# A change to a kernel

A Trainium2 kernel in Tile for eight cores. Each change is traced through the code before it is run; then its result is given, and at the end why.

## The inputs

From the reference program:

~~~python
D_MODEL = 1024
BATCH = 1
SEQ = 128
DEPTH = 2
DEC_BATCH = 1
DEC_SEQ = 512
PAST_LEN = 128
GRID_W = 64
POOL_WINDOWS = (2, 4, 8, 16)
POOL_GROUPS = 4
POOL_CH = D_MODEL // 16
POOL_WIDTH = POOL_GROUPS * POOL_CH
FNET_HEADS = 4
FNET_CH = D_MODEL // 16
FNET_WIDTH = FNET_HEADS * FNET_CH
ATTN_HEADS = 4
QK_DIM = D_MODEL // 16
V_DIM = 2 * QK_DIM
Q_WIDTH = ATTN_HEADS * 2 * QK_DIM
ATTN_WIDTH = ATTN_HEADS * V_DIM
IN_WIDTH = POOL_WIDTH + FNET_WIDTH + 2 * Q_WIDTH + ATTN_WIDTH
MIX_WIDTH = POOL_WIDTH + FNET_WIDTH + ATTN_WIDTH
IN_SPLITS = (POOL_WIDTH, POOL_WIDTH + FNET_WIDTH, POOL_WIDTH + FNET_WIDTH + Q_WIDTH, POOL_WIDTH + FNET_WIDTH + 2 * Q_WIDTH)
D_FF = 2816
N_MOD = 9
ROPE_BASE = 10000.0
ROPE_AXIS_DIM = QK_DIM // 2
Q_BLOCK = 128
ATTN_SCALE = QK_DIM ** -0.5
EPS = 1e-6
kernel_name = 'hybrid_pool_fourier_diffattn_prefix_step'
_drawn_inputs = setup_float32
def setup_float32(seed: int = 0) -> dict:
    key = jax.random.key(0)
    ks = jax.random.split(key, 25)
    def nrm(i, shape, s):
        return jax.random.normal(ks[i], shape, jnp.float32) * s
    return {
        'x_prompt': nrm(0, (BATCH, SEQ, D_MODEL), 1.0),
        'x_sample': nrm(1, (DEC_BATCH, DEC_SEQ, D_MODEL), 1.0),
        'cache_k': nrm(2, (DEC_BATCH, DEPTH, PAST_LEN, ATTN_HEADS, 2 * QK_DIM), 1.0),
        'cache_v': nrm(3, (DEC_BATCH, DEPTH, PAST_LEN, ATTN_HEADS, V_DIM), 1.0),
        'c': nrm(4, (DEC_BATCH, D_MODEL), 1.0),
        'c_ctx': nrm(5, (D_MODEL,), 1.0),
        'norm_g': 1.0 + nrm(6, (DEPTH, 3, D_MODEL), 0.1),
        'ada_w': nrm(7, (DEPTH, D_MODEL, N_MOD * D_MODEL), 0.5 * D_MODEL ** -0.5),
        'ada_b': nrm(8, (DEPTH, N_MOD * D_MODEL), 0.02),
        'ffn1_wi': nrm(9, (DEPTH, D_MODEL, 2 * D_FF), D_MODEL ** -0.5),
        'ffn1_wo': nrm(10, (DEPTH, D_FF, D_MODEL), D_FF ** -0.5),
        'ffn2_wi': nrm(11, (DEPTH, D_MODEL, 2 * D_FF), D_MODEL ** -0.5),
        'ffn2_wo': nrm(12, (DEPTH, D_FF, D_MODEL), D_FF ** -0.5),
        'w_in': nrm(13, (DEPTH, D_MODEL, IN_WIDTH), D_MODEL ** -0.5),
        'w_out': nrm(14, (DEPTH, MIX_WIDTH, D_MODEL), MIX_WIDTH ** -0.5),
        'q_norm_g': 1.0 + nrm(15, (DEPTH, QK_DIM), 0.1),
        'k_norm_g': 1.0 + nrm(16, (DEPTH, QK_DIM), 0.1),
        'lam_q1': nrm(17, (DEPTH, QK_DIM), 0.1),
        'lam_k1': nrm(18, (DEPTH, QK_DIM), 0.1),
        'lam_q2': nrm(19, (DEPTH, QK_DIM), 0.1),
        'lam_k2': nrm(20, (DEPTH, QK_DIM), 0.1),
        'attn_out_g': 1.0 + nrm(21, (DEPTH, V_DIM), 0.1),
        'pool_w': nrm(22, (DEPTH, POOL_GROUPS, POOL_CH, POOL_CH), POOL_CH ** -0.5),
        'pool_scale': 1.0 + nrm(23, (DEPTH, POOL_WIDTH), 0.1),
        'fnet_w': nrm(24, (DEPTH, FNET_HEADS, FNET_CH, FNET_CH), FNET_CH ** -0.5),
    }
def setup_float32(seed=0):
    import zlib
    import numpy as np
    out = dict(_drawn_inputs(seed))
    spreads = {}
    factors = {'q_norm_g': 5.733,
     'lam_q1': 8.0,
     'lam_k1': 7.757,
     'lam_q2': 2.868,
     'lam_k2': 8.0,
     'attn_out_g': 2.683,
     'pool_scale': 2.994}
    for name, (base, spread) in spreads.items():
        noise = np.random.default_rng([zlib.crc32(name.encode()), seed]).standard_normal(out[name].shape)
        drawn = base * np.exp(spread * noise) if base else spread * noise
        out[name] = jnp.asarray(drawn.astype(out[name].dtype))
    for name, factor in factors.items():
        out[name] = (out[name] * factor).astype(out[name].dtype)
    return out
def setup_inputs():
    return {k: jnp.asarray(v).astype(jnp.bfloat16) for k, v in setup_float32(0).items()}
~~~

## The kernel

This version passes the check below. Parts that the changes do not touch are left out, as marked.

~~~python
import math
import numpy as np
import ml_dtypes
import concourse.bass as bass
from concourse import mybir
from concourse.kernels.custom_comms.mesh import tile_mesh_allgather_device, tile_mesh_alltoall_device
BF = mybir.dt.bfloat16
F32 = mybir.dt.float32
ALU = mybir.AluOpType
ACTF = mybir.ActivationFunctionType
AX = mybir.AxisListType
GROUPS = [list(range(8))]
ALL = ("core_a", "core_b", "hbm")
D = 1024
FF = 2816
FC = FF // 8
EPS = 1e-6
SCALE = 64 ** -0.5
LAM_INIT = [0.8 - 0.6 * math.exp(-0.3 * l) for l in range(2)]
P_, S0, S1 = 0, 1, 2
STREAMS = [(512, 128, 1, 0), (0, 256, 2, 1), (256, 256, 2, 1)]
FT = [(0, 128), (128, 128), (256, 96)]
ADA = [(0, 16), (16, 48), (48, 72)]
def input_shard_spec():
    return {
        "x_prompt": (None, None, ALL),
        "x_sample": (None, None, ALL),
        "cache_k": (None, None, None, ("core_a", "core_b"), None),
        "cache_v": (None, None, None, ("core_a", "core_b"), None),
        "c": (None, ALL),
        "c_ctx": (ALL,),
# ... lines 32 to 37 left out
def _bf(a):
    return np.ascontiguousarray(np.asarray(a, dtype=np.float32).astype(ml_dtypes.bfloat16))
def _tables():
    inv = 1.0 / (10000.0 ** (np.arange(0, 32, 2, dtype=np.float64) / 32))
# ... lines 42 to 46 left out
    cos = np.tile(np.cos(ang), (2, 1))
    sin = np.tile(np.sin(ang), (2, 1))
# ... lines 49 to 54 left out
    def pool(L, w):
        i = np.arange(L)
        lo, hi = np.clip(i - w // 2, 0, L), np.clip(i + w // 2, 0, L)
        m = np.zeros((L, L))
        for a in range(L):
            m[a, lo[a]:hi[a]] = 1.0 / (hi[a] - lo[a])
        return m - np.eye(L)
    def dft(L):
        a = 2 * np.pi * (np.outer(np.arange(L), np.arange(L)) % L) / L
        return np.cos(a) / math.sqrt(L), np.sin(a) / math.sqrt(L)
    c64, s64 = dft(64)
    big = np.zeros((8, 128, 4, 1024))
    small = np.zeros((8, 128, 256))
    ac = np.zeros((8, 64, 128))
    for r in range(8):
        for L in (512, 128):
            if r < 4:
                m1, m2 = pool(L, (2, 4, 8, 16)[r]), np.zeros((L, L))
            else:
                m1, m2 = dft(L)
            both = np.concatenate([m1.T, m2.T], axis=1)
            if L == 512:
                big[r] = both.reshape(4, 128, 1024).transpose(1, 0, 2)
# ... lines 78 to 92 left out
    blk[64:, 1] = 1.0
    return dict(cos=_bf(cos), sin=_bf(sin), rotT=_bf(rot.T), big=_bf(big), small=_bf(small), ac=_bf(ac),
                mask=mask, sel=sel, blk=_bf(blk), ident=_bf(np.eye(128)))
def kernel(tc, ins, outs):
    nc = tc.nc
    V, S, P, T, SY = nc.vector, nc.scalar, nc.gpsimd, nc.tensor, nc.sync
    con = {k: nc.inline_tensor(v, name="tab_" + k) for k, v in _tables().items()}
    pid = nc.partition_id()
    ET = mybir.EngineType
    from contextlib import ExitStack
    with ExitStack() as es:
# ... lines 104 to 106 left out
        py = es.enter_context(tc.psum_pool(name="py", bufs=2))
        pm = es.enter_context(tc.psum_pool(name="pm", bufs=2))
        es.enter_context(tc.manual_schedule(engines={ET.PE, ET.Activation, ET.DVE, ET.SP, ET.Pool}))
        def wt(shape, name, dt=BF):
            return wp.tile(shape, dt, name=name)
        def at(shape, name, dt=BF, bufs=None):
            return ap.tile(shape, dt, name=name) if bufs is None else ap.tile(shape, dt, name=name, bufs=bufs)
        def zt():
            return pz.tile([128, 2, 512], F32, name="zt")
        def yt(shape=(128, 512), dt=F32):
            return py.tile(list(shape), dt, name="yt")
        def mt(shape=(128, 512), dt=F32):
            return pm.tile(list(shape), dt, name="mt")
        def bcast(dst, src, pattern, stream):
            tile_mesh_allgather_device(tc, dst, src, pattern, replica_groups=GROUPS, stream=stream)
        last = [None]
        def mm(*a, **k):
            last[0] = T.matmul(*a, **k)
        def spin(k, ps=None):
            ps = mt() if ps is None else ps
            for _ in range(k):
                T.matmul(ps[:], junk[:, 0:128], junk[:], start=True, stop=True)
        def small_load(out, in_):
            S.dma_start(out=out, in_=in_)
        def load(out, in_, gate=None):
            d = SY.dma_start(out=out, in_=in_)
            g = last[0] if gate is None else gate
            if g is not None and gate is not False:
                tc.add_manual_dep(d.ins, g.ins.name,
                                  mybir.DependencyInfo(mybir.DependencyClass.Sync, mybir.DependencyReason.DATA),
                                  reason="load order")
# ... lines 138 to 143 left out
        S.dma_start(out=cond_raw[:, 0:1], in_=ins["c_ctx"][:].rearrange("(p o) -> p o", o=1))
        S.dma_start(out=cond_raw[:, 1:2], in_=ins["c"][:, :].rearrange("o p -> p o"))
        adas = [[None] * 3 for _ in range(2)]
        def load_ada(l, g, gate=None):
            a, b = ADA[g]
            adas[l][g] = wp.tile([128, (b - a) * 128], BF, name=f"ada{g}")
            load(adas[l][g][:], ins["ada_w"][l, :, a * 128:b * 128], gate)
# ... lines 151 to 161 left out
        wi, wo = {}, {}
        def load_wi(l, which, j, gate=None):
            if j == 0:
                wi[l, which] = wt([128, 8, 2, FC], f"wi{which}")
            src = ins[f"ffn{which}_wi"]
            load(wi[l, which][:, :, j, :], src[l, :, bass.ds(pid * FC + j * FF, FC)].rearrange("(k p) f -> p k f", p=128),
                 gate)
        def load_wo(l, which, gate=None):
            o = wt([128, 3, D], f"wo{which}")
            so = ins[f"ffn{which}_wo"]
            load(o[:, 0:2, :], so[l, 0:256, :].rearrange("(k p) f -> p k f", p=128), gate)
            load(o[0:96, 2, :], so[l, 256:352, :], gate)
            wo[l, which] = o
# ... lines 175 to 184 left out
        ownm = [wt([128, 9, 2], f"ownm{l}", F32) for l in range(2)]
# ... lines 186 to 188 left out
        adrc = {}
        def ada_mm(l, g):
            a, b = ADA[g]
            n = (b - a) * 2
            ps = mt((128, n))
            for i in range(b - a):
                mm(ps[:, 2 * i:2 * i + 2], adas[l][g][:, i * 128:(i + 1) * 128], cond[:], start=True, stop=True)
            part = at([128, n], f"adpart{g}", F32, bufs=1)
            r = V.tensor_copy(part[:], ps[:])
            rc = at([128, 8, n], f"adrecv{g}", F32, bufs=1)
            bcast(rc[:], part[:], "R p f -> S p R f", "ada")
            adrc[l, g] = rc
            return r
        def ada_post(l, g):
            a, b = ADA[g]
            rc = adrc[l, g]
            mv = mods[l][:, a:b, :]
            r = V.tensor_reduce(mv.rearrange("p g c -> p (g c)"), rc[:].rearrange("p r f -> p f r"), axis=AX.X, op=ALU.add)
            V.tensor_tensor(mv, mv, adab[l][:, a:b].unsqueeze(2).to_broadcast([128, b - a, 2]), op=ALU.add)
            m0, m1 = a // 8, b // 8
            V.tensor_copy(ownm[l][:, m0:m1, :].unsqueeze(2),
                          mv.rearrange("p (m k) c -> p m k c", k=8)[:, :, bass.ds(pid, 1), :])
            for s in range(3):
                if m0 <= 3 * s + 1 < m1:
                    V.scalar_tensor_tensor(gmod[l][:, s, :], ownm[l][:, 3 * s + 1, :], 1.0,
                                           vec[:, 3 * l + s:3 * l + s + 1].to_broadcast([128, 2]), op0=ALU.add, op1=ALU.mult)
                if s != 1 and m0 <= 3 * s + 2 < m1:
                    V.tensor_scalar(ownm[l][:, 3 * s + 2, :], ownm[l][:, 3 * s + 2, :], 0.25, None, op0=ALU.mult)
            return r
        xT = wt([128, 640], "xT", F32)
        HO = [2, 0, 0]
        hT = [wt([128, 8, HO[i] + n + 2 * t], f"hT{i}") for i, (_, n, t, _c) in enumerate(STREAMS)]
        yrecv = [wt([128, 8, n], f"yrecv{i}") for i, (_, n, t, _c) in enumerate(STREAMS)]
        msgs, sqs = [None] * 3, [None] * 3
        def norm_sq(ci):
            c0, n, t, c = STREAMS[ci]
            msgs[ci] = at([128, n + 2 * t], f"msg{ci}", bufs=1)
            sqs[ci] = at([128, n], f"sq{ci}", bufs=1)
            S.activation(sqs[ci][:], xT[:, c0:c0 + n], ACTF.Square)
        def norm_msg(l, s, ci):
            c0, n, t, c = STREAMS[ci]
            return V.tensor_scalar(msgs[ci][:, 0:n], xT[:, c0:c0 + n], gmod[l][:, s, c:c + 1], None, op0=ALU.mult)
        def norm_ss(ci):
            c0, n, t, c = STREAMS[ci]
            ps = mt((128, t))
            for i in range(t):
                mm(ps[:, i:i + 1], sqs[ci][:, i * 128:(i + 1) * 128], ones[:], start=True, stop=True)
            hl = msgs[ci][:, n:n + 2 * t].rearrange("p (t j) -> p t j", j=2)
            V.tensor_copy(hl[:, :, 0], ps[:])
            V.tensor_tensor(hl[:, :, 1], ps[:], hl[:, :, 0], op=ALU.subtract)
        def norm_send(l, s, ci):
            if ci == P_:
                V.tensor_copy(hT[P_][:, :, 0:2], mods[l][:, 24 * s:24 * s + 8, :])
            bcast(hT[ci][:, :, HO[ci]:], msgs[ci][:], "R p f -> S p R f", f"h{ci}")
        def norm_a(l, s, ci):
            norm_sq(ci)
            norm_msg(l, s, ci)
        def norm_b(l, s, ci):
            norm_ss(ci)
            norm_send(l, s, ci)
        def newton(out, x, shape):
            I32 = mybir.dt.int32
            sh, a = at(shape, "nw_s", I32), at(shape, "nw_a", F32)
            V.tensor_scalar(sh[:], x[:].bitcast(I32), 1, None, op0=ALU.logical_shift_right)
            V.tensor_scalar(out[:].bitcast(I32), sh[:], -1, 0x5F3759DF, op0=ALU.mult, op1=ALU.add)
            for _ in range(2):
                V.scalar_tensor_tensor(a[:], out[:], -0.5, out[:], op0=ALU.mult, op1=ALU.mult)
                V.tensor_tensor(a[:], a[:], x[:], op=ALU.mult)
                V.scalar_tensor_tensor(out[:], a[:], 1.5, out[:], op0=ALU.add, op1=ALU.mult)
        def rstd_a(ci, dve=False, mix=False):
            _, n, t, _c = STREAMS[ci]
            ss = at([128, t], f"ss{ci}", F32)
            V.tensor_reduce(ss[:], hT[ci][:, :, HO[ci] + n:].rearrange("p r (t j) -> p t r j", j=2), axis=AX.XY,
                                op=ALU.add)
            V.tensor_scalar(ss[:], ss[:], 1.0 / D, EPS, op0=ALU.mult, op1=ALU.add)
            rb = at([128, t], f"rb{ci}")
            rs = at([128, t], f"rs{ci}", F32)
# ... lines 266 to 268 left out
            else:
                P.tensor_tensor(rb[:], ss[:], neghalf[:, 0:t], op=ALU.pow)
                if mix:
                    P.tensor_tensor(rs[:], ss[:], neghalf[:, 0:t], op=ALU.pow)
            return rs, rb
        def rstd_b(ci, rb, width):
            _, n, t, _c = STREAMS[ci]
            ps = mt((128, n))
            for i in range(t):
                mm(ps[:, i * 128:(i + 1) * 128], rb[:, i:i + 1].to_broadcast([128, 128]), ident[:], start=True, stop=True)
            rT = at([128, width], f"rT{ci}", bufs=1)
            S.activation(rT[:, 0:n], ps[:], ACTF.Copy)
            return rT
        cbs = {}
        def ffn(l, s, ci, first=False):
            c0, n, t, c = STREAMS[ci]
            which = 1 if s == 0 else 2
            w = wi[l, which]
            h = hT[ci]
            pr = ci == P_
            off = HO[ci]
            if pr:
                cbs[l, s] = wt([128, 3, 2, 2], f"cb{which}", F32)
            cb = cbs[l, s]
            _, rb = rstd_a(ci, first)
            rT = None
            gs, pend = [], []
            def wi_mm(z, j, f):
                f0, fm = FT[f]
                for k in range(8):
                    mm(z[0:fm, j, 0:off + n], w[:, k, j, f0:f0 + fm], h[:, k, 0:off + n], start=k == 0, stop=k == 7)
            def consume(f, z):
                f0, fm = FT[f]
                if pr:
                    V.tensor_copy(cb[0:fm, f, :, :], z[0:fm, :, 0:2])
                tt = at([128, 2, n], f"tt{ci}", bufs=3 if pr else 2)
                V.tensor_tensor(tt[0:fm], z[0:fm, :, off:off + n], rT[0:fm, 0:n].unsqueeze(1).to_broadcast([fm, 2, n]),
                                op=ALU.mult)
                g = at([128, n], f"g{ci}_{f}", bufs=1)
                nb = 3 if pr else 2
                x0, th = at([128, n], f"x0{ci}", F32, bufs=nb), at([128, n], f"th{ci}", F32, bufs=nb)
                S.activation(x0[0:fm], tt[0:fm, 0, :], ACTF.Identity, bias=cb[0:fm, f, 0, c:c + 1])
                S.activation(th[0:fm], x0[0:fm], ACTF.Tanh, scale=0.5)
                def gate():
                    V.scalar_tensor_tensor(x0[0:fm], th[0:fm], 1.0, x0[0:fm], op0=ALU.add, op1=ALU.mult)
                    V.scalar_tensor_tensor(g[0:fm], tt[0:fm, 1, :], cb[0:fm, f, 1, c:c + 1], x0[0:fm], op0=ALU.add,
                                           op1=ALU.mult)
                gs.append(g)
                pend.append(gate)
            if pr:
                for f in range(3):
                    z = yt()[:, 0:260].rearrange("p (j f) -> p j f", j=2)
                    for j in range(2):
                        wi_mm(z, j, f)
                    if f == 1:
                        rT = rstd_b(ci, rb, n)
                        consume(0, prev)
                        consume(1, z)
                        pend[0]()
# ... lines 328 to 348 left out
            snd = ap.tile([128, 8, n], BF, name=f"snd{ci}", tag=f"snd{ci}", bufs=1)
# ... lines 350 to 354 left out
            def yb(b, f):
                f0, fm = FT[f]
                for i in range(nd):
                    d = b * nd + i
                    mm(banks[b][:, i * n:(i + 1) * n], wo[l, which][0:fm, f, d * 128:(d + 1) * 128], gs[f][0:fm, :],
                       start=f == 0 and i == 0, stop=f == 2 and i == nd - 1)
            for b in range(len(banks)):
                yb(b, 0)
            if pr:
                yield
            for b in range(len(banks)):
                yb(b, 1)
            yield
            sv = [snd[:, b * nd:(b + 1) * nd, :].rearrange("p d f -> p (d f)") for b in range(len(banks))]
            if not pr:
                yb(2, 2)
                yb(3, 2)
                S.activation(snd[:, 4:8, :].rearrange("p d f -> p (d f)"), zy[:].rearrange("p a b -> p (a b)"), ACTF.Copy)
            yb(0, 2)
            S.activation(sv[0], banks[0], ACTF.Copy)
            yb(1, 2)
            V.tensor_copy(sv[1], banks[1])
            tile_mesh_alltoall_device(tc, yrecv[ci][:], snd[:], "R p S f -> S p R f", replica_groups=GROUPS, stream=f"h{ci}")
            yield
        fin = [wt([128, n], f"fin{i}") for i, (_, n, t, _c) in enumerate(STREAMS)]
        def residual(l, s, ci, y):
            c0, n, t, c = STREAMS[ci]
            dst = fin[ci][:] if l == 1 and s == 2 else xT[:, c0:c0 + n]
            V.scalar_tensor_tensor(dst, y, ownm[l][:, 3 * s + 2, c:c + 1], xT[:, c0:c0 + n], op0=ALU.mult, op1=ALU.add)
        def recv(l, s, ci):
            c0, n, t, c = STREAMS[ci]
            r = yrecv[ci]
            i = V.tensor_tensor(r[:, 0:4, :], r[:, 0:4, :], r[:, 4:8, :], op=ALU.add)
            V.tensor_tensor(r[:, 0:2, :], r[:, 0:2, :], r[:, 2:4, :], op=ALU.add)
            u1 = at([128, n], f"u1_{ci}", F32, bufs=1)
            V.tensor_tensor(u1[:], r[:, 0, :], r[:, 1, :], op=ALU.add)
            residual(l, s, ci, u1[:])
            return i
        def final(ci):
            c0, n, t, c = STREAMS[ci]
            tm = at([128, t, 128], f"tm{ci}", bufs=1)
            ps = mt((128, t, 128), BF)
            for i in range(t):
                T.transpose(ps[:, i, :], fin[ci][:, i * 128:(i + 1) * 128], ident[:])
            V.tensor_copy(tm[:], ps[:])
            full = ap.tile([128, t, 8, 128], BF, name=f"full{ci}", tag=f"snd{ci}", bufs=1)
            bcast(full[:], tm[:], "R p t f -> S p t R f", f"h{ci}")
            fv = full[:].rearrange("p t r f -> p t (r f)")
            if ci == P_:
                SY.dma_start(out=outs[0][0, :, :], in_=fv[:, 0, :])
            else:
                SY.dma_start(out=outs[1][0, c0:c0 + n, :].rearrange("(t p) f -> p t f", p=128), in_=fv)
        wqk, wvu, wuo, woo, kraw, vraw, polw, fnew, pscl = {}, {}, {}, {}, {}, {}, {}, {}, {}
        def load_win(l):
            a = wt([128, 8, 2, 128], "wqk_")
            b = wt([128, 8, 192], "wvu_")
            win = ins["w_in"]
            def cols(first, n, scale, sh=0):
                base = ((pid >> 1) & 3) * scale + first if sh else pid * scale + first
                return win[l, :, bass.ds(base, n)].rearrange("(k p) f -> p k f", p=128)
            load(a[:, :, 1, :], cols(1024, 128, 128, 1))
            load(a[:, :, 0, :], cols(512, 128, 128, 1))
            load(b[:, :, 0:128], cols(1536, 128, 128, 1))
            load(b[:, :, 128:192], cols(0, 64, 64))
            wqk[l], wvu[l] = a, b
        def load_small(l):
            kraw[l] = wt([128, 128], "kraw_")
            vraw[l] = wt([128, 128], "vraw_")
            small_load(kraw[l][:], ins["cache_k"][0, l, :, 0, :])
            small_load(vraw[l][:], ins["cache_v"][0, l, :, 0, :])
            polw[l] = wt([64, 64], "polw_")
            fnew[l] = wt([64, 64], "fnew_")
            pscl[l] = wt([64, 1], "pscl_")
            small_load(polw[l][:], ins["pool_w"][l, bass.ds(pid & 3, 1), :, :].rearrange("o c d -> (o c) d"))
            small_load(fnew[l][:], ins["fnet_w"][l, bass.ds(pid & 3, 1), :, :].rearrange("o c d -> (o c) d"))
            small_load(pscl[l][:], ins["pool_scale"][l, bass.ds((pid & 3) * 64, 64)].rearrange("(p o) -> p o", o=1))
        def load_wout(l):
            u = wt([64, 8, 128], "wuo_")
            o = wt([128, 4, 128], "woo_")
            load(u[:], ins["w_out"][l, 0:512, :].rearrange("(k p) f -> p k f", p=64))
            load(o[:], ins["w_out"][l, 512:1024, :].rearrange("(k p) f -> p k f", p=128))
            wuo[l], woo[l] = u, o
        cosT, sinT = wt([128, 512], "cosT"), wt([128, 512], "sinT")
        rotT, blk = wt([128, 128], "rotT"), wt([128, 2], "blk")
        big, small = wt([128, 4, 1024], "big"), wt([128, 256], "small")
        ac = wt([64, 128], "ac")
        mask, sel = wt([64, 2], "mask", F32), wt([128, 2], "sel", F32)
        lamv = wt([128, 4, 2, 64], "lamv")
        def own(name):
            c = con[name]
            if len(c.shape) == 3:
                return c[bass.ds(pid, 1), :, :].rearrange("o p f -> (o p) f")
            return c[bass.ds(pid, 1), :, :, :].rearrange("o p t f -> (o p) t f")
        def load_tabs():
            small_load(rotT[:], con["rotT"][:, :])
            small_load(blk[:], con["blk"][:, :])
            small_load(ac[:], own("ac"))
            small_load(mask[:], own("mask"))
            small_load(sel[:], own("sel"))
            small_load(small[:], own("small"))
        def load_lam():
            for j, nm in enumerate(("lam_q1", "lam_k1", "lam_q2", "lam_k2")):
                small_load(lamv[:, j, :, :], ins[nm][:, :].partition_broadcast(128))
        lp = wt([128, 2, 2, 64], "lp", F32)
        lame = wt([128, 2, 2], "lame", F32)
        neglam = wt([128, 2], "neglam", F32)
        def prep_lam_a():
            for j in range(2):
                V.tensor_tensor(lp[:, j, :, :], lamv[:, 2 * j, :, :], lamv[:, 2 * j + 1, :, :], op=ALU.mult)
            V.tensor_reduce(lame[:], lp[:], axis=AX.X, op=ALU.add)
        def prep_lam_b():
            S.activation(lame[:], lame[:], ACTF.Exp)
            for l in range(2):
                V.scalar_tensor_tensor(neglam[:, l:l + 1], lame[:, 1, l:l + 1], -LAM_INIT[l], lame[:, 0, l:l + 1],
                                       op0=ALU.add, op1=ALU.subtract)
        coskq = wt([128, 2, 384], "coskq")
        sinkq = wt([128, 2, 384], "sinkq")
        half = pid & 1
        def prep_sin():
            for ci in range(2):
                S.activation(sinkq[:, ci, 0:256], sinT[:, ci * 256:ci * 256 + 256], ACTF.Copy)
                S.activation(sinkq[:, ci, 256:384], sinT[:, bass.ds(half * 128 + ci * 256, 128)], ACTF.Copy)
        mixc = {}
        def prep_mix(l):
            kT = wt([128, 640], "kT_")
            vv = wt([128, 5, 192], "vv_")
# ... lines 481 to 485 left out
            wsel = wt([64, 64], "wsel_")
            V.tensor_scalar(wsel[:], polw[l][:], mask[:, 0:1], None, op0=ALU.mult)
            V.scalar_tensor_tensor(wsel[:], fnew[l][:], mask[:, 1:2], wsel[:], op0=ALU.mult, op1=ALU.add)
            sc = wt([64, 1], "sc_", F32)
            V.scalar_tensor_tensor(sc[:], pscl[l][:], mask[:, 0:1], mask[:, 1:2], op0=ALU.mult, op1=ALU.add)
            sbf = wt([128, 8, 2], "sbf_")
            V.tensor_copy(sbf[:], mods[l][:, 24:32, :])
            rk, rq = wt([128, 128], "rk_"), wt([128, 128], "rq_")
            S.activation(rk[:], rotT[:], ACTF.Copy, scale=kg)
            S.activation(rq[:], rotT[:], ACTF.Copy, scale=qg[:])
            S.activation(vv[:, 0, 0:128], vraw[l][:], ACTF.Copy)
            mixc[l] = dict(kT=kT, vv=vv, qg=qg, kg=kg, rk=rk, rq=rq, og=og, sc=sc, wsel=wsel, sbf=sbf)
        def prep_mix_pe(l):
            mc = mixc[l]
            tp = mt((128, 128), BF)
            T.transpose(tp[:], kraw[l][:], ident[:])
            S.activation(mc["kT"][:, 0:128], tp[:], ACTF.Copy)
            ps = mt((128, 64))
            mm(ps[:], ac[:], mc["wsel"][:], start=True, stop=True)
            mc["ast"] = wt([128, 64], "ast_")
            S.activation(mc["ast"][:], ps[:], ACTF.Copy)
        def prep_cos(l):
            mc = mixc[l]
            for ci in range(2):
                S.activation(coskq[:, ci, 0:256], cosT[:, ci * 256:ci * 256 + 256], ACTF.Copy, scale=mc["kg"])
                S.activation(coskq[:, ci, 256:384], cosT[:, bass.ds(half * 128 + ci * 256, 128)], ACTF.Copy,
                             scale=mc["qg"][:])
        def prep_cvu(l):
            cvu = wt([128, 2, 192], "cvu_", F32)
            ps = mt((128, 2, 192))
            for c in range(2):
                for k in range(8):
                    mm(ps[:, c, :], mixc[l]["sbf"][:, k, c:c + 1].to_broadcast([128, 128]), wvu[l][:, k, :], start=k == 0,
                       stop=k == 7)
            S.activation(cvu[:], ps[:], ACTF.Copy)
            mixc[l]["cvu"] = cvu
        qTs = {}
        def mix_in(l, ci):
# ... lines 524 to 536 left out
            if not pr:
                hq = ap.tile([128, 8, 128], BF, name="hq", tag=f"snd{ci}", bufs=1)
# ... lines 539 to 609 left out
        def umix(l, pr):
            mc = mixc[l]
            n = 128 if pr else 512
            ps = yt()
            for j in range(2):
                if pr:
                    mm(ps[j * 64:j * 64 + 64, 0:128], mc["vP"][:, 128:192], small[:, j * 128:(j + 1) * 128], start=True,
                       stop=True)
                else:
                    for i in range(4):
                        mm(ps[j * 64:j * 64 + 64, :], mc["vv"][:, 1 + i, 128:192], big[:, i, j * 512:(j + 1) * 512],
                           start=i == 0, stop=i == 3)
            st = at([128, n], f"ust{n}", bufs=1)
            S.activation(st[:], ps[:, 0:n], ACTF.Copy)
            yield
            ps = yt()
            mm(ps[0:64, 0:n], mc["ast"][:], st[:], start=True, stop=True)
            um = at([64, n], f"um{n}", bufs=1)
            S.activation(um[:], ps[0:64, 0:n], ACTF.Copy, scale=mc["sc"][:])
            bcast(urecv[:, :, 512:640] if pr else urecv[:, :, 0:512], um[:], "R p f -> S p R f", "mu")
            yield
# ... lines 631 to 685 left out
        def newcache(l):
            mc = mixc[l]
            tp = mt((128, 128), BF)
            T.transpose(tp[:], mc["kP"][:], ident[:])
            kv = at([128, 128], "kv", bufs=1)
            V.tensor_scalar(kv[:], tp[:], sel[:, 0:1], None, op0=ALU.mult)
            V.scalar_tensor_tensor(kv[:], mc["vP"][:, 0:128], sel[:, 1:2], kv[:], op0=ALU.mult, op1=ALU.add)
            kr = wt([128, 8, 128], f"kvrecv{l}")
            bcast(kr[:], kv[:], "R p f -> S p R f", "kv")
            return kr
        def store_cache(l, kr):
            v = kr[:].rearrange("p (h s) f -> p h s f", s=2)
            SY.dma_start(out=outs[2][0, l, :, :, :], in_=v[:, :, 0, :])
            SY.dma_start(out=outs[3][0, l, :, :, :], in_=v[:, :, 1, :])
        def mix_out(l, ci):
            c0, n, t, c = STREAMS[ci]
            y = yt()
            for r in range(8):
                mm(y[:, 0:n], wuo[l][:, r, :], urecv[:, r, c0:c0 + n], start=r == 0, stop=False)
            yield
            q0 = {P_: 256, S0: 0, S1: 128}[ci]
            for h in range(4):
                mm(y[:, 0:n].rearrange("p (s j) -> p s j", s=2), woo[l][:, h, :], orecv[:, 2 * h:2 * h + 2, q0:q0 + n // 2],
                   start=False, stop=h == 3)
            residual(l, 1, ci, y[:, 0:n])
            yield
        def drive(gen, hooks):
            for i, _ in enumerate(gen):
                for f in hooks.get(i, ()):
                    f()
        def nx(g):
            return lambda: next(g, None)
        def L(f, *a):
            return lambda: f(*a)
        def run(g):
            for _ in g:
                pass
        def xpose(t):
            tp = mt((128, 128), BF)
            T.transpose(tp[:], xs_raw[:, t, :] if t < 4 else xp_raw[:], ident[:])
            V.tensor_copy(xT[:, t * 128:(t + 1) * 128], tp[:])
        xpose(4)
        tp = mt((128, 6), BF)
# ... lines 729 to 732 left out
        V.tensor_copy(adab[0][:], tp[:])
        norm_sq(P_)
        g0 = ada_mm(0, 0)
        load_wi(0, 1, 0, g0)
        norm_ss(P_)
        for t in range(4):
            xpose(t)
        norm_sq(S0)
        norm_sq(S1)
        ada_post(0, 0)
        g1 = norm_msg(0, 0, P_)
        norm_send(0, 0, P_)
        load_wi(0, 1, 1, g1)
        norm_msg(0, 0, S0)
        norm_ss(S0)
        norm_send(0, 0, S0)
        norm_msg(0, 0, S1)
        norm_ss(S1)
        norm_send(0, 0, S1)
        def load_vecs():
            for j, nm in enumerate(("q_norm_g", "k_norm_g")):
                for hlf in range(2):
                    small_load(vec_raw[6 + 2 * j:8 + 2 * j, hlf * 64:hlf * 64 + 64], ins[nm][:, :])
            small_load(vec_raw[10:12, :], ins["attn_out_g"][:, :])
            small_load(adab_raw[1][:], ins["ada_b"][1, :].rearrange("(g p) -> g p", p=128))
        def prep_vec():
            tp = mt((128, 12), BF)
            T.transpose(tp[:], vec_raw[:], ident[0:12, 0:12])
            V.tensor_copy(vec[:, 6:12], tp[:, 6:12])
            tp = mt((128, 72), BF)
            T.transpose(tp[:], adab_raw[1][:], ident[0:72, 0:72])
            V.tensor_copy(adab[1][:], tp[:])
        def load_rope():
            load(cosT[:], con["cos"][:, :])
            load(sinT[:], con["sin"][:, :])
        def load_big():
            load(big[:], own("big"))
        spin(4)
        f0 = ffn(0, 0, P_, True)
        next(f0)
        load_wo(0, 1)
        next(f0)
        load_ada(0, 1)
        next(f0)
        load_vecs()
        load_tabs()
        run(f0)
        drive(ffn(0, 0, S0), {
            0: [L(ada_mm, 0, 1), L(load_win, 0), L(load_small, 0)],
            2: [L(ada_post, 0, 1)],
            3: [L(recv, 0, 0, P_), L(norm_a, 0, 1, P_), load_rope],
            5: [L(norm_b, 0, 1, P_), prep_vec, L(load_ada, 0, 2)],
            6: [L(prep_mix, 0)],
            7: [],
        })
        mps = [None, None]
        for l in range(2):
            mp = mix_in(l, P_) if l == 0 else mps[1]
            up = umix(l, True)
            m0, m1 = mix_in(l, S0), mix_in(l, S1)
            ap_, a0, a1 = attend(l, 256, 64, True), attend(l, 0, 128, False), attend(l, 128, 128, False)
            us = umix(l, False)
            xP, x0, x1 = (mix_out(l, ci) for ci in range(3))
            fp = ffn(l, 2, P_)
            if l == 0:
                drive(ffn(0, 0, S1), {
                    0: [nx(mp), L(prep_mix_pe, 0), load_big],
                    1: [L(recv, 0, 0, S0), L(norm_a, 0, 1, S0), L(prep_cvu, 0), load_lam],
                    2: [nx(mp), L(load_wi, 0, 2, 0), prep_sin],
                    3: [L(ada_mm, 0, 2)],
                    4: [L(norm_b, 0, 1, S0), nx(mp), L(load_wi, 0, 2, 1)],
                    5: [nx(mp), nx(up), L(ada_post, 0, 2)],
                    6: [prep_lam_a, L(load_wout, 0), L(load_ada, 1, 0)],
                    7: [nx(m0), nx(up), prep_lam_b],
                })
            else:
                drive(ffn(1, 0, S1), {
                    0: [nx(ap_), nx(ap_)],
                    1: [L(recv, 1, 0, S0), L(norm_a, 1, 1, S0)],
                    2: [nx(ap_)],
                    3: [nx(ap_)],
                    4: [L(norm_b, 1, 1, S0), nx(ap_)],
                    5: [nx(ap_)],
                    6: [nx(ap_)],
                    7: [nx(m0)],
                })
            if l == 1:
                run(xP)
                norm_a(1, 2, P_)
            next(m0)
            if l == 1:
                norm_b(1, 2, P_)
            else:
                next(ap_)
                next(ap_)
            r = recv(l, 0, S1)
            norm_a(l, 1, S1)
            if l == 0:
                load_wo(0, 2, r)
                prep_cos(0)
            next(m0)
            norm_b(l, 1, S1)
            next(m0)
            if l == 1:
                next(fp)
                next(fp)
            else:
                next(ap_)
            next(m0)
            if l == 0:
                next(ap_)
            next(m0)
            if l == 1:
                next(fp)
            else:
                next(ap_)
                next(ap_)
                next(ap_)
            next(m1)
            next(m1)
            next(m1)
            next(m1)
            if l == 0:
                run(xP)
                norm_a(0, 2, P_)
            next(us)
            next(m1)
            next(us)
            next(m1)
            if l == 0:
                norm_b(0, 2, P_)
            next(a0)
            next(a0)
            next(a1)
            next(a1)
            if l == 0:
                next(fp)
                next(fp)
                next(fp)
            next(a0)
            next(a1)
            run(fp)
            next(a0)
            next(a0)
            next(a1)
            next(a1)
            next(x0)
            next(a0)
            next(a0)
            next(a1)
            next(a1)
            next(x0)
            norm_a(l, 2, S0)
            next(x1)
            norm_b(l, 2, S0)
            next(x1)
            norm_a(l, 2, S1)
            spin(2)
            norm_b(l, 2, S1)
            kr = [None]
            def cache(l=l, kr=kr):
                kr[0] = newcache(l)
            def put_cache(l=l, kr=kr):
                store_cache(l, kr[0])
            if l == 0:
                load_wi(1, 1, 0)
                drive(ffn(0, 2, S0), {
                    0: [L(ada_mm, 1, 0)],
                    1: [L(recv, 0, 2, P_), L(load_wi, 1, 1, 1)],
                    2: [L(ada_post, 1, 0), L(norm_a, 1, 0, P_), L(load_wo, 1, 1), L(load_ada, 1, 1)],
                    3: [L(norm_b, 1, 0, P_)],
                    4: [cache, L(load_win, 1), L(load_small, 1)],
                    6: [put_cache],
                    7: [L(load_ada, 1, 2)],
                })
                drive(ffn(1, 0, P_), {0: [L(ada_mm, 1, 1), L(load_wout, 1)]})
                drive(ffn(0, 2, S1), {
                    0: [L(ada_post, 1, 1)],
                    1: [L(recv, 0, 2, S0), L(norm_a, 1, 0, S0)],
                    3: [L(recv, 1, 0, P_), L(norm_a, 1, 1, P_)],
                    4: [L(norm_b, 1, 0, S0), L(prep_mix, 1)],
                    5: [L(norm_b, 1, 1, P_), L(prep_mix_pe, 1)],
                    6: [L(ada_mm, 1, 2), L(prep_cos, 1)],
                    7: [L(prep_cvu, 1)],
                })
                load_wi(1, 2, 0)
                mp = mps[1] = mix_in(1, P_)
                up = umix(1, True)
                drive(ffn(1, 0, S0), {
                    0: [nx(mp)],
                    1: [L(recv, 0, 2, S1), L(norm_a, 1, 0, S1), L(load_wi, 1, 2, 1)],
                    2: [nx(mp)],
                    3: [nx(mp), L(load_wo, 1, 2)],
                    4: [L(norm_b, 1, 0, S1), nx(mp), nx(up)],
                    5: [nx(up)],
                    6: [L(ada_post, 1, 2)],
                })
            else:
                drive(ffn(1, 2, S0), {
                    0: [cache],
                    1: [L(recv, 1, 2, P_)],
                    3: [L(final, P_)],
                    5: [put_cache],
                })
                drive(ffn(1, 2, S1), {
                    1: [L(recv, 1, 2, S0)],
                    3: [L(final, S0)],
                })
                recv(1, 2, S1)
                final(S1)
~~~

## The check

Each version is built for the chip and then run in the instruction-level simulator with its race detector on. The run must end, and the outputs must be finite and agree with the reference within bounds. A version can fail by a data race, a semaphore race, a deadlock, NaN or inf, wrong values, a read of memory that it has not written, or a refusal by the build. The simulator fills memory that was never written with NaN and refuses most reads of bytes that still belong to an earlier tile. Tile gives a tile its slot at its first write; tiles of one tag take their slots in the order in which the code first writes them, while other ready work may be reordered; a deadlock over slots is found when the kernel is built.

## Change 1, to the kernel above

~~~diff
--- before.py
+++ after.py
@@ -3,7 +3,7 @@
 import ml_dtypes
 import concourse.bass as bass
 from concourse import mybir
-from concourse.kernels.custom_comms.mesh import tile_mesh_allgather_device, tile_mesh_alltoall_device
+from concourse.kernels.custom_comms.mesh import tile_mesh_allgather_device, tile_mesh_alltoall_device, tile_mesh_einops_device
 BF = mybir.dt.bfloat16
 F32 = mybir.dt.float32
 ALU = mybir.AluOpType
@@ -306,7 +306,7 @@
                                 op=ALU.mult)
                 g = at([128, n], f"g{ci}_{f}", bufs=1)
                 nb = 3 if pr else 2
-                x0, th = at([128, n], f"x0{ci}", F32, bufs=nb), at([128, n], f"th{ci}", F32, bufs=nb)
+                x0, th = at([128, n], f"x0{ci}", bufs=nb), at([128, n], f"th{ci}", F32, bufs=nb)
                 S.activation(x0[0:fm], tt[0:fm, 0, :], ACTF.Identity, bias=cb[0:fm, f, 0, c:c + 1])
                 S.activation(th[0:fm], x0[0:fm], ACTF.Tanh, scale=0.5)
                 def gate():
@@ -374,16 +374,25 @@
             S.activation(sv[0], banks[0], ACTF.Copy)
             yb(1, 2)
             V.tensor_copy(sv[1], banks[1])
-            tile_mesh_alltoall_device(tc, yrecv[ci][:], snd[:], "R p S f -> S p R f", replica_groups=GROUPS, stream=f"h{ci}")
+            if summed(l, s, ci):
+                tile_mesh_einops_device(tc, yrecv[ci][:, 0, :], snd[:], reduce="R p S f -> S p f", op=ALU.add,
+                                        replica_groups=GROUPS, stream=f"h{ci}")
+            else:
+                tile_mesh_alltoall_device(tc, yrecv[ci][:], snd[:], "R p S f -> S p R f", replica_groups=GROUPS,
+                                          stream=f"h{ci}")
             yield
         fin = [wt([128, n], f"fin{i}") for i, (_, n, t, _c) in enumerate(STREAMS)]
         def residual(l, s, ci, y):
             c0, n, t, c = STREAMS[ci]
             dst = fin[ci][:] if l == 1 and s == 2 else xT[:, c0:c0 + n]
-            V.scalar_tensor_tensor(dst, y, ownm[l][:, 3 * s + 2, c:c + 1], xT[:, c0:c0 + n], op0=ALU.mult, op1=ALU.add)
+            return V.scalar_tensor_tensor(dst, y, ownm[l][:, 3 * s + 2, c:c + 1], xT[:, c0:c0 + n], op0=ALU.mult, op1=ALU.add)
+        def summed(l, s, ci):
+            return ci == P_ or (l, s) == (0, 2) or (ci == S0 and s == 2)
         def recv(l, s, ci):
             c0, n, t, c = STREAMS[ci]
             r = yrecv[ci]
+            if summed(l, s, ci):
+                return residual(l, s, ci, r[:, 0, :])
             i = V.tensor_tensor(r[:, 0:4, :], r[:, 0:4, :], r[:, 4:8, :], op=ALU.add)
             V.tensor_tensor(r[:, 0:2, :], r[:, 0:2, :], r[:, 2:4, :], op=ALU.add)
             u1 = at([128, n], f"u1_{ci}", F32, bufs=1)
@@ -418,16 +427,17 @@
             load(b[:, :, 128:192], cols(0, 64, 64))
             wqk[l], wvu[l] = a, b
         def load_small(l):
+            ld = small_load if l == 0 else load
             kraw[l] = wt([128, 128], "kraw_")
             vraw[l] = wt([128, 128], "vraw_")
-            small_load(kraw[l][:], ins["cache_k"][0, l, :, 0, :])
-            small_load(vraw[l][:], ins["cache_v"][0, l, :, 0, :])
+            ld(kraw[l][:], ins["cache_k"][0, l, :, 0, :])
+            ld(vraw[l][:], ins["cache_v"][0, l, :, 0, :])
             polw[l] = wt([64, 64], "polw_")
             fnew[l] = wt([64, 64], "fnew_")
             pscl[l] = wt([64, 1], "pscl_")
-            small_load(polw[l][:], ins["pool_w"][l, bass.ds(pid & 3, 1), :, :].rearrange("o c d -> (o c) d"))
-            small_load(fnew[l][:], ins["fnet_w"][l, bass.ds(pid & 3, 1), :, :].rearrange("o c d -> (o c) d"))
-            small_load(pscl[l][:], ins["pool_scale"][l, bass.ds((pid & 3) * 64, 64)].rearrange("(p o) -> p o", o=1))
+            ld(polw[l][:], ins["pool_w"][l, bass.ds(pid & 3, 1), :, :].rearrange("o c d -> (o c) d"))
+            ld(fnew[l][:], ins["fnet_w"][l, bass.ds(pid & 3, 1), :, :].rearrange("o c d -> (o c) d"))
+            ld(pscl[l][:], ins["pool_scale"][l, bass.ds((pid & 3) * 64, 64)].rearrange("(p o) -> p o", o=1))
         def load_wout(l):
             u = wt([64, 8, 128], "wuo_")
             o = wt([128, 4, 128], "woo_")
@@ -779,12 +789,14 @@
         run(f0)
         drive(ffn(0, 0, S0), {
             0: [L(ada_mm, 0, 1), L(load_win, 0), L(load_small, 0)],
-            2: [L(ada_post, 0, 1)],
-            3: [L(recv, 0, 0, P_), L(norm_a, 0, 1, P_), load_rope],
-            5: [L(norm_b, 0, 1, P_), prep_vec, L(load_ada, 0, 2)],
-            6: [L(prep_mix, 0)],
-            7: [],
+            3: [L(recv, 0, 0, P_), L(norm_sq, P_), L(ada_post, 0, 1), L(norm_msg, 0, 1, P_), load_rope],
+            4: [L(load_ada, 0, 2)],
+            5: [L(norm_b, 0, 1, P_)],
+            7: [prep_vec],
         })
+        def seq(g, k):
+            for _ in range(k):
+                next(g)
         mps = [None, None]
         for l in range(2):
             mp = mix_in(l, P_) if l == 0 else mps[1]
@@ -796,35 +808,31 @@
             fp = ffn(l, 2, P_)
             if l == 0:
                 drive(ffn(0, 0, S1), {
-                    0: [nx(mp), L(prep_mix_pe, 0), load_big],
-                    1: [L(recv, 0, 0, S0), L(norm_a, 0, 1, S0), L(prep_cvu, 0), load_lam],
-                    2: [nx(mp), L(load_wi, 0, 2, 0), prep_sin],
-                    3: [L(ada_mm, 0, 2)],
-                    4: [L(norm_b, 0, 1, S0), nx(mp), L(load_wi, 0, 2, 1)],
-                    5: [nx(mp), nx(up), L(ada_post, 0, 2)],
-                    6: [prep_lam_a, L(load_wout, 0), L(load_ada, 1, 0)],
-                    7: [nx(m0), nx(up), prep_lam_b],
+                    0: [L(prep_mix, 0), load_big],
+                    1: [L(recv, 0, 0, S0), L(norm_a, 0, 1, S0), load_lam, nx(mp)],
+                    2: [L(load_wi, 0, 2, 0), prep_sin],
+                    3: [L(prep_mix_pe, 0), nx(mp)],
+                    4: [L(norm_b, 0, 1, S0), L(load_wi, 0, 2, 1), L(prep_cvu, 0)],
+                    5: [nx(mp)],
+                    6: [L(load_wout, 0), L(load_ada, 1, 0), L(ada_mm, 0, 2)],
+                    7: [nx(m0), prep_lam_a, prep_lam_b],
                 })
             else:
                 drive(ffn(1, 0, S1), {
-                    0: [nx(ap_), nx(ap_)],
+                    0: [nx(mp)],
                     1: [L(recv, 1, 0, S0), L(norm_a, 1, 1, S0)],
-                    2: [nx(ap_)],
-                    3: [nx(ap_)],
-                    4: [L(norm_b, 1, 1, S0), nx(ap_)],
-                    5: [nx(ap_)],
-                    6: [nx(ap_)],
+                    2: [nx(mp)],
+                    3: [nx(mp)],
+                    4: [L(norm_b, 1, 1, S0), nx(up)],
+                    5: [nx(ap_), nx(ap_), nx(up)],
                     7: [nx(m0)],
                 })
-            if l == 1:
-                run(xP)
-                norm_a(1, 2, P_)
+            if l == 0:
+                next(mp)
             next(m0)
-            if l == 1:
-                norm_b(1, 2, P_)
-            else:
-                next(ap_)
-                next(ap_)
+            if l == 0:
+                next(up)
+            seq(ap_, 2)
             r = recv(l, 0, S1)
             norm_a(l, 1, S1)
             if l == 0:
@@ -833,42 +841,25 @@
             next(m0)
             norm_b(l, 1, S1)
             next(m0)
-            if l == 1:
-                next(fp)
-                next(fp)
-            else:
-                next(ap_)
-            next(m0)
             if l == 0:
-                next(ap_)
-            next(m0)
-            if l == 1:
-                next(fp)
-            else:
-                next(ap_)
-                next(ap_)
-                next(ap_)
-            next(m1)
-            next(m1)
-            next(m1)
-            next(m1)
-            if l == 0:
-                run(xP)
-                norm_a(0, 2, P_)
+                next(up)
+                ada_post(0, 2)
+            seq(ap_, 2)
+            seq(m0, 2)
+            run(ap_)
+            seq(m1, 2)
+            run(xP)
+            norm_a(l, 2, P_)
+            seq(m1, 2)
             next(us)
+            norm_b(l, 2, P_)
             next(m1)
             next(us)
             next(m1)
-            if l == 0:
-                norm_b(0, 2, P_)
-            next(a0)
-            next(a0)
-            next(a1)
-            next(a1)
-            if l == 0:
-                next(fp)
-                next(fp)
-                next(fp)
+            seq(fp, 2)
+            seq(a0, 2)
+            seq(a1, 2)
+            next(fp)
             next(a0)
             next(a1)
             run(fp)
@@ -898,34 +889,35 @@
                 load_wi(1, 1, 0)
                 drive(ffn(0, 2, S0), {
                     0: [L(ada_mm, 1, 0)],
-                    1: [L(recv, 0, 2, P_), L(load_wi, 1, 1, 1)],
-                    2: [L(ada_post, 1, 0), L(norm_a, 1, 0, P_), L(load_wo, 1, 1), L(load_ada, 1, 1)],
-                    3: [L(norm_b, 1, 0, P_)],
-                    4: [cache, L(load_win, 1), L(load_small, 1)],
-                    6: [put_cache],
+                    1: [L(recv, 0, 2, P_), L(load_wi, 1, 1, 1), L(norm_sq, P_), L(ada_post, 1, 0)],
+                    2: [L(load_wo, 1, 1), L(load_ada, 1, 1)],
+                    3: [L(norm_msg, 1, 0, P_)],
+                    4: [L(norm_b, 1, 0, P_)],
+                    5: [L(load_win, 1), L(load_small, 1)],
                     7: [L(load_ada, 1, 2)],
                 })
-                drive(ffn(1, 0, P_), {0: [L(ada_mm, 1, 1), L(load_wout, 1)]})
+                drive(ffn(1, 0, P_), {0: [L(load_wout, 1)], 4: [cache]})
                 drive(ffn(0, 2, S1), {
-                    0: [L(ada_post, 1, 1)],
-                    1: [L(recv, 0, 2, S0), L(norm_a, 1, 0, S0)],
-                    3: [L(recv, 1, 0, P_), L(norm_a, 1, 1, P_)],
-                    4: [L(norm_b, 1, 0, S0), L(prep_mix, 1)],
-                    5: [L(norm_b, 1, 1, P_), L(prep_mix_pe, 1)],
-                    6: [L(ada_mm, 1, 2), L(prep_cos, 1)],
-                    7: [L(prep_cvu, 1)],
+                    0: [L(ada_mm, 1, 1)],
+                    1: [],
+                    2: [],
+                    3: [L(recv, 0, 2, S0), L(norm_a, 1, 0, S0)],
+                    5: [L(recv, 1, 0, P_), L(norm_sq, P_), L(ada_post, 1, 1)],
+                    6: [L(norm_b, 1, 0, S0), put_cache],
+                    7: [L(norm_msg, 1, 1, P_)],
                 })
                 load_wi(1, 2, 0)
                 mp = mps[1] = mix_in(1, P_)
                 up = umix(1, True)
                 drive(ffn(1, 0, S0), {
-                    0: [nx(mp)],
-                    1: [L(recv, 0, 2, S1), L(norm_a, 1, 0, S1), L(load_wi, 1, 2, 1)],
-                    2: [nx(mp)],
-                    3: [nx(mp), L(load_wo, 1, 2)],
-                    4: [L(norm_b, 1, 0, S1), nx(mp), nx(up)],
-                    5: [nx(up)],
-                    6: [L(ada_post, 1, 2)],
+                    0: [L(norm_b, 1, 1, P_)],
+                    1: [L(prep_mix, 1)],
+                    2: [L(ada_mm, 1, 2)],
+                    3: [L(recv, 0, 2, S1), L(norm_a, 1, 0, S1), L(load_wi, 1, 2, 1)],
+                    4: [L(prep_mix_pe, 1)],
+                    5: [L(prep_cvu, 1), nx(mp)],
+                    6: [L(norm_b, 1, 0, S1), L(load_wo, 1, 2), L(prep_cos, 1)],
+                    7: [],
                 })
             else:
                 drive(ffn(1, 2, S0), {
~~~

### Trace

1. The hunks, in order.
   - Import: adds `tile_mesh_einops_device`.
   - `consume`: `x0{ci}` goes from F32 to BF, with the same tag and bufs.
   - `ffn` tail: for `summed` cases a reducing exchange writes `yrecv[ci][:, 0, :]`; other cases keep the all-to-all. `residual` returns its instruction, `summed` is new, and `recv` gets a short path.
   - `load_small`: layer 1 issues from `SY` through `load`.
   - `drive(ffn(0, 0, S0))`: moves `ada_post(0, 1)` to trip 3 behind `recv`, `load_ada(0, 2)` to 4 and `prep_vec` to 7; `prep_mix` leaves.
   - Both `S1` drives and the body of the layer loop: new order of `mp`, `up`, `ap_`, `xP`, `fp`, `ada_post(0, 2)`.
   - The layer 1 preparation drives: `ada_post(1, 0)`, `ada_post(1, 1)`, `ada_mm(1, 2)`, the `prep_*` calls and the cache calls move; the entry `6: [L(ada_post, 1, 2)]` is deleted.

2. The BF `x0`. `S.activation(x0[0:fm], ...)` writes it, `th` is F32 from `x0`, and `gate` multiplies in place with `scalar_tensor_tensor`. All are SBUF tiles; the tile shrinks and its tag keeps one dtype for all uses. Rounding of `x0` to bf16 adds about 2^-9 relative, the size that `g` (already BF) carries. Nothing breaks here.

3. Does the short `recv` agree with its producer? `summed(l, s, ci)` is evaluated with the same arguments on both sides: `ffn(l, s, ci)` sends and `recv(l, s, ci)` receives. For `(0,0,P_)` it is true, so `yrecv[0][:, 0, :]`, shape [128,128], is written and read. For `(0,0,S0)` the test gives `ci == P_` false, `(0,0)` not `(0,2)`, `s == 2` false, so all 8 slots arrive and are summed. `summed` is defined before any `ffn` body runs. The internals of the reducing helper are not printed and are not judged.

4. `load_small(1)` through `load`: `ld(out, in_)` matches `load(out, in_, gate=None)`, and the gate is the last matmul. These are plain loads without a cast; the Trainium skill's DMA page places those on SP or ACT. No failure follows from the printed lines.

5. The move of `ada_post(0, 1)`. Which columns does it produce? `ADA = [(0, 16), (16, 48), (48, 72)]`, and `m0, m1 = a // 8, b // 8`.
   - Group 0: m0, m1 = 0, 2, so `ownm[0][:, 0:2, :]` is written.
   - Group 1: 2, 6, so `ownm[0][:, 2:6, :]` is written, and index 2 (s = 0) is then scaled by 0.25.
   - Group 2: 6, 9, so `ownm[0][:, 6:9, :]` is written.

6. Who reads index 2? `residual(l, s, ci, y)` takes `ownm[l][:, 3 * s + 2, c:c + 1]`; with s = 0 that is index 2. Old order: trip 2 of `ffn(0, 0, S0)` ran `ada_post(0, 1)`, and trip 3 ran `recv(0, 0, P_)`. New trip 3: `L(recv, 0, 0, P_), L(norm_sq, P_), L(ada_post, 0, 1)`. `recv` comes first and, being `summed`, calls `residual` at once, reading `ownm[0][:, 2, 0:1]`.

7. Could another write precede that read? The only earlier call is `ada_post(0, 0)`, which stops at index 1. The tile is `wt([128, 9, 2], f"ownm{l}", F32)`, whose slot it already holds from that write, so the bytes of index 2 belong to `ownm0` itself but hold no value. Could the schedule turn the two round? `tc.manual_schedule` names `ET.DVE`, both instructions are on `V`, and tracing meets the read before the write, so the dependency is a write after a read. The order is as written. Lines 186 to 188 are left out; among the printed lines only `ada_post` writes `ownm`.

8. Effect: `scalar_tensor_tensor` multiplies y by the unwritten column and adds into `xT[:, 512:640]`. With the simulator's fill the column is NaN on every partition, so all of the prompt's residual stream becomes NaN. `norm_sq(P_)` squares it, `norm_msg` multiplies it, and the broadcast carries it to all cores. The later `ada_post(0, 1)` corrects only subsequent readers, such as `recv(0, 0, S0)`.

9. The same pattern in layer 1: in `ffn(0, 2, S1)` trip 5, `L(recv, 1, 0, P_)` comes before `L(ada_post, 1, 1)`, while index 2 of `ownm[1]` comes from group 1. The prompt column is unwritten there too. By contrast `recv(0, 2, P_)` ahead of `ada_post(1, 0)` reads `ownm[0]` index 8, written by `ada_post(0, 2)` earlier; that one is sound.

10. The deleted `ada_post(1, 2)`. New calls with group 2: `ada_post(0, 2)` under `if l == 0:`, and nothing for layer 1, although `ada_mm(1, 2)` still runs. `norm_a(1, 2, P_)` then reads `gmod[1][:, 2, :]`, which needs index 7 of `ownm[1]`; `norm_send(1, 2, P_)` reads `mods[1][:, 48:56, :]`; `residual(1, 2, ...)` reads index 8. No printed line writes these for layer 1. A second, independent fault of the same kind, met later.

11. Remaining places.
   - `prep_vec` at trip 7 still precedes `prep_mix(0)` at trip 0 of the next drive.
   - `ada_mm(0, 2)` at trip 6 follows `load_ada(0, 2)`, and `ada_post(0, 2)` follows it.
   - `prep_cvu(0)` now follows the second `nx(mp)`; the lines of `mix_in` that would show whether step two reads `cvu` are left out.
   - `4: [cache]` in `ffn(1, 0, P_)` needs five yields; three are printed and lines 328 to 348 are left out, so the count stays open.

12. Weighing. Step 6 is met first in the run and is certain on every schedule: the same engine reads the gate column before its only printed writer. Step 10 repeats the fault in layer 1. The tag `ownm0` has only one tile, so no earlier tile wrote these bytes and the refusal for another tile's bytes does not apply; the fill makes the value NaN, which passes through `xT` to the outputs. The forecast is a failure showing as NaN; a report of an unwritten read is the nearest alternative.

Verdict before the run: it produces NaN or inf (chance of passing: 4 in 100).

### Result

The version read memory that it had not written, or went out of bounds.

~~~text
concourse.bass_interp.WorkerFailure: Worker process crashed during simulation: 2 (exit code 1), 3 (exit code 1), 4 (exit code 1), 5 (exit code 1), 6 (exit code 1), 7 (exit code 1), 8 (exit code 1)
Worker 2 raised RuntimeError: Attempt to read data for sbuf tensor ownm0_150 (id: 22) accessed memory that's uninitialized
(The other workers' errors are in this exception's `raised`, and on stderr.)
~~~

## Trying a fix

Step 6 found it: worker 2's tensor `ownm0_150` is layer 0's `ownm0`, whose index 2 `recv(0, 0, P_)` reads before `ada_post(0, 1)`. Steps 9 and 10 name the siblings in `ownm[1]`. The repair supplies each write before its first reader, keeping the new trips.

~~~diff
--- before.py
+++ after.py
@@ -790,5 +790,5 @@
         drive(ffn(0, 0, S0), {
             0: [L(ada_mm, 0, 1), L(load_win, 0), L(load_small, 0)],
-            3: [L(recv, 0, 0, P_), L(norm_sq, P_), L(ada_post, 0, 1), L(norm_msg, 0, 1, P_), load_rope],
+            3: [L(ada_post, 0, 1), L(recv, 0, 0, P_), L(norm_sq, P_), L(norm_msg, 0, 1, P_), load_rope],
             4: [L(load_ada, 0, 2)],
             5: [L(norm_b, 0, 1, P_)],
@@ -903,5 +903,5 @@
                     2: [],
                     3: [L(recv, 0, 2, S0), L(norm_a, 1, 0, S0)],
-                    5: [L(recv, 1, 0, P_), L(norm_sq, P_), L(ada_post, 1, 1)],
+                    5: [L(ada_post, 1, 1), L(recv, 1, 0, P_), L(norm_sq, P_)],
                     6: [L(norm_b, 1, 0, S0), put_cache],
                     7: [L(norm_msg, 1, 1, P_)],
@@ -918,5 +918,5 @@
                     5: [L(prep_cvu, 1), nx(mp)],
                     6: [L(norm_b, 1, 0, S1), L(load_wo, 1, 2), L(prep_cos, 1)],
-                    7: [],
+                    7: [L(ada_post, 1, 2)],
                 })
             else:
~~~

Groups 0, 1 and 2 now fill `ownm[l]` before each printed reader in both layers. `ada_post(1, 2)` follows `ada_mm(1, 2)` by five trips and opens no new tile. The failing version reached simulation, so its generator counts and slots were accepted, and no count changes. The main risk is a fault that the first read hid, such as a semaphore race in the reducing exchange or in the left-out parts of `mix_in`. A pass is likelier. Chance of passing: 77 in 100.

The patched version passed the check.

The pass confirms that the reported read of index 2 is gone, and no semaphore race of the kind that the forecast feared showed. The patch cures the fault. It gives up the prompt's `recv` running on `V` ahead of group 1's `ada_post`, which the change had arranged in both layers. No run tested the two layer 1 edits alone, so the need for them rests on the printed lines; the patched version was not run on a chip.

## Why change 1 failed

The rule comes from the code: a gate must be computed before `residual` uses it, and under `manual_schedule` the written order on `V` stands. Before the change each `ada_post` of group 1 ran in an earlier trip or drive than the prompt's `recv`, and `ada_post(1, 2)` was called. A chip would be harmed too (not run), because the residual would be scaled by leftover bytes.

The trace in hindsight. The cause was right: steps 5 to 7 decided it. Only the way it shows was wrong.

Step 8 is false in "all of the prompt's residual stream becomes NaN": the read itself was refused, so nothing went on to `xT`. Its "the broadcast carries it to all cores" falls with it. Step 12 is false in "The forecast is a failure showing as NaN" and in "which passes through `xT` to the outputs": the run ended on an uninitialized read, which the step had named as the nearest alternative.

The doubt over the left-out lines near `ownm` is settled: they did not fill what was read. Steps 9 and 10 hold by the printed lines, and the patched version has neither fault. The doubts in step 11 over `cvu` and the yield count rested on left-out lines; the patched version leaves both places unchanged and passes.

To carry over. When a change moves or deletes calls that fill parts of one tile group by group, map each group to its indices and check that every reader's index is written earlier in the order as coded. A receive shortened to apply its gate at once still reads that gate.
